# A change to a kernel

A Trainium2 kernel in raw Bass. Each change is traced through the code before it is run; then its result is given, and at the end why.

## The inputs

From the reference program:

~~~python
D_MODEL = 1024
BATCH = 1
SEQ = 256
DEPTH = 1
GRID_W = 64
CTX_LEN = 256
N_MIXERS = 2
M_HEADS = 4
M_DV = D_MODEL // M_HEADS
M_DK = M_DV // 2
M_CHUNK = 128
M_PROJ = 2 * M_HEADS * M_DK + 2 * M_HEADS * M_DV + 4 * M_HEADS
F_GROUPS = 8
F_GROUP_DIM = D_MODEL // F_GROUPS
FFN_DIM = 2816
CONV_W = 3
EPS = 1e-6
PLE_DIM = 256
MIX_WIDTH = D_MODEL
GDN_WIDTH = D_MODEL // 2
GDN_HEAD_DIM = 128
GDN_HEADS = GDN_WIDTH // GDN_HEAD_DIM
FOX_WIDTH = MIX_WIDTH - GDN_WIDTH
FOX_HEAD_DIM = 64
FOX_HEADS = FOX_WIDTH // FOX_HEAD_DIM
CONV_WIDTH = 4
CHUNK = 64
Q_BLOCK = 128
D_FF = -(-8 * D_MODEL // (3 * 256)) * 256
IN_SIZES = [3 * GDN_WIDTH, GDN_WIDTH, GDN_HEADS, GDN_HEADS, 3 * FOX_WIDTH, FOX_HEADS]
D_IN = sum(IN_SIZES)
IN_SPLITS = [sum(IN_SIZES[:i + 1]) for i in range(len(IN_SIZES) - 1)]
_drawn_inputs = setup_inputs
def setup_inputs(seed=0):
    out = dict(first_inputs(seed))
    for name, value in second_inputs(seed + 1).items():
        if name != "x":
            out[name + "_2"] = value
    return out
def setup_inputs(seed=0):
    import zlib
    import numpy as np
    out = dict(_drawn_inputs(seed))
    spreads = {}
    factors = {'ffn_conv_b': 6.832, 'ple_norm_w_2': 4.374}
    for name, (base, spread) in spreads.items():
        noise = np.random.default_rng([zlib.crc32(name.encode()), seed]).standard_normal(out[name].shape)
        drawn = base * np.exp(spread * noise) if base else spread * noise
        out[name] = __import__('jax').numpy.asarray(drawn.astype(out[name].dtype))
    for name, factor in factors.items():
        out[name] = (out[name] * factor).astype(out[name].dtype)
    return out
~~~

## The kernel

This version passes the check below. Parts that the changes do not touch are left out, as marked.

~~~python
from contextlib import ExitStack
import concourse.bass as bass
from concourse import mybir
F32 = mybir.dt.float32
F32R = mybir.dt.float32r
ALU = mybir.AluOpType
ACT = mybir.ActivationFunctionType
AX_X = mybir.AxisListType.X
P = 128
T = 256
TT = T // P
D = 1024
KD = D // P
ADA_BANKS = (0, 1, 0, 5)
NB = 512
# ... lines 16 to 18 left out
MH, DK, DV = 4, 128, 256
FF = 2816
KF = FF // P
PAIRS = KF // 2
ROUND = 3
ROUNDS = PAIRS // ROUND
GRID_W = 64
GH, GD = 4, 128
# ... lines 27 to 32 left out
NORM_BANKS = {"norm2": (6, 7, 2, 3), "norm3": (2, 3, 4, 5), "norm4": (4, 5, 6, 7), "norm5": (4, 5, 6, 7)}
# ... lines 34 to 36 left out
def plan_groups(I):
    groups, split, at = [], [], {}
    def add(w, k0, nk, c0, ncol, consumer="split"):
# ... lines 40 to 80 left out
        tiles("gdn", w_in, 2 * j * P)
# ... lines 82 to 92 left out
        tiles("gate_up", I["w_gate_up_2"][0], 2 * j * P)
        tiles("gate_up", I["w_gate_up_2"][0], FF + 2 * j * P)
# ... lines 95 to 101 left out
def two_blocks(nc, I, out):
    groups, split, at = plan_groups(I)
# ... lines 104 to 106 left out
    with ExitStack() as ctx:
        sems = {}
        def S(name):
            if name not in sems:
                sems[name] = ctx.enter_context(nc.semaphore(name))
            return sems[name]
        FAMILY = {
            "ss": (("norm1", 4), ("head", 8), ("post1", 8), ("post2", 8), ("gdn", 8), ("norm4", 4), ("norm5", 4),
                   ("final", 4)),
            "rstd": (("norm1", 2), ("head", 4), ("post1", 4), ("post2", 4), ("gdn", 2), ("norm4", 2), ("norm5", 2),
                     ("final", 2)),
            "t0_done": (("mix_out", 1), ("down", 1), ("att_out", 1), ("ple_g", 1)),
            "diag": (("norm1", 4), ("norm2", 2), ("norm3", 2), ("norm4", 2), ("norm5", 2)),
        }
# ... lines 121 to 128 stand in the diff
        def base(kind, name):
            before = 0
            for stage, n in FAMILY[kind]:
                if stage == name:
                    return before
                before += n
        def sb(scope, name, shape, dt=F32):
            return scope.enter_context(nc.sbuf_tensor(name, shape, dt))
        ps = ctx.enter_context(nc.psum_tensor("ps", [P, 8, NB], F32))
# ... lines 138 to 141 left out
        full = sb(ctx, "full", [P, KD, T])
        yg = full[:].rearrange("p k t -> p (k t)").rearrange("p (t n) -> p t n", t=TT)
        h_hi = sb(ctx, "h_hi", [P, KD, T], F32R)
        h_lo = sb(ctx, "h_lo", [P, KD, T], F32R)
# ... lines 146 to 151 left out
        diag = sb(ctx, "diag", [P, 2 * TT, P])
# ... lines 153 to 156 left out
        for name, src in VEC:
# ... lines 158 to 162 left out
        def pcol(name, k):
            return cols[:, bass.ds(col[name] + k, 1)]
# ... lines 165 to 168 left out
        mod2 = sb(ctx, "mod2", [P, 2 * KD])
        mhalf = sb(ctx, "mhalf", [P, 16])
        ss = sb(ctx, "ss", [P, 64])
        rstd = sb(ctx, "rstd", [P, 64])
# ... lines 173 to 177 left out
        with ExitStack() as b1:
            gp1 = sb(b1, "gp1", [P, D])
            gp2 = sb(b1, "gp2", [P, D])
# ... lines 181 to 183 left out
            with ExitStack() as mx:
# ... lines 185 to 213 left out
                bias = sb(mx, "bias", [P, 2, NB])
# ... lines 215 to 235 left out
        with ExitStack() as b2:
# ... lines 237 to 241 left out
            mix = qk_n[:].rearrange("p a t n -> p (a t n)").rearrange("p (t n) -> p t n", t=TT)
# ... lines 243 to 291 left out
        hi_ready, lo_ready, group_used = S("hi_ready"), S("lo_ready"), S("group_used")
# ... lines 293 to 295 left out
            return raw[:, g % RING, :nk * ncol].rearrange("p (k n) -> p k n", k=nk)
        def part_view(part, s):
            _, nk, ncol, _ = groups[split[s]]
# ... lines 299 to 308 stand in the diff
                step(ROUNDS, u)
        def chained(eng, name):
            count = [0]
            def link(ins):
                count[0] += 1
                ins.then_inc(S(name), 1)
                eng.wait_ge(S(name), count[0])
            return link
        def first_pairs():
            for two in (0, 2):
                for part, whole in ((h_hi, full), (c_hi, cfull)):
# ... lines 320 to 323 left out
        def _(sp):
# ... lines 325 to 336 left out
            def loads(name, w, halves):
                def step(r, u):
                    starts = [h + 2 * P * (ROUND * r + u) for h in halves]
                    if r is not ROUNDS:
                        for c0 in starts:
                            sp.lower_val(4 * c0)
                    for half, c0 in enumerate(starts):
                        s, later = in_round(at[name][2 * u + half], r)
                        sp.wait_ge(lo_ready, s - RING + 1 + 2 * ROUND * later)
                        sp.dma_start(raw_view(split[s]), w[:, bass.ds(c0, 2 * P)].rearrange("(k p) n -> p k n", p=P))\
                            .then_inc(raw_in[split[s] % RING], 16)
                rounds(sp, step)
            first, last = split[at["up"][0]], split[at["up"][-1]]
# ... lines 350 to 365 left out
        def _(pool):
# ... lines 367 to 373 left out
                pool.tensor_tensor(rstd[:, c0:c0 + n], s, mhalf[:, 0:n], ALU.pow).then_inc(S("rstd"), 1)
# ... lines 375 to 442 left out
            def post_norm(post, norm):
                for t in range(TT):
                    pool.wait_ge(S("ss"), base("ss", post) + 3 * (t + 1))
                    rms_scale(post, SS[post] + t, 1, halves=True)
                    pool.wait_ge(S("ss"), base("ss", post) + 3 * (t + 1) + 2)
                    rms_scale(norm, SS[norm] + t, 1, halves=True)
# ... lines 449 to 496 left out
            for t in range(TT):
                pool.wait_ge(S("ss"), base("ss", "gdn") + GH * (t + 1))
# ... lines 499 to 504 left out
        def _(act):
            s_next = [0]
            def hi_until(n):
                while s_next[0] < min(n, n_split):
                    s = s_next[0]
                    raw_arrived(act, split[s])
                    if s >= RING:
                        act.wait_ge(group_used, s - RING + 1)
                    act.copy(part_view(w_hi, s), raw_view(split[s])).then_inc(hi_ready, 1)
                    s_next[0] += 1
            def hi_ahead(s0, r, u):
                s, r = in_round(s0 + 2 * u, r)
                raw_arrived(act, split[s], r)
                act.wait_ge(group_used, s - RING + 1 + 2 * ROUND * r)
                act.copy(part_view(w_hi, s), raw_view(split[s])).then_inc(hi_ready, 1)
            def load(dst, src, sem_name):
                act.dma_start(dst, src).then_inc(S(sem_name), 16)
            n_sums = [0]
            def sum_sq(src, c, width=D):
                n_sums[0] += 1
                act.activation(junk[:, 0:src.shape[-1]], src, ACT.Square, scale=width ** -0.5, accum_out=ss[:, c:c + 1]).then_inc(S("ss"), 1)
                act.wait_ge(S("ss"), n_sums[0])
# ... lines 527 to 533 stand in the diff
                    for t in range(TT):
                        if n == 1 and t == 0:
                            act.wait_ge(S("t0_done"), base("t0_done", product) + 1)
# ... lines 537 to 542 stand in the diff
                hi_until(done + 2)
            def hi_T(name, banks, scale, shift=None, pairs=range(KD // 2)):
                for i in pairs:
                    act.wait_ge(S("tr"), base("tr", name) + i + 1)
                    for k in (2 * i, 2 * i + 1):
                        src = ps[:, banks[i], k % 2 * T:(k % 2 + 1) * T]
                        if shift is None:
                            ins = act.activation(h_hi[:, k, :], src, ACT.Copy, scale=scale(k))
# ... lines 551 to 556 stand in the diff
            act.wait_ge(S("vec_T"), 1)
            act.activation(cpad[:, :, 0:2], ps[:, 7, 0:2 * KD].rearrange("p (c k) -> p k c", c=2), ACT.Silu)\
                .then_inc(S("c_ready"), 1)
            load(ctx_tok, I["ctx"][0].rearrange("(t p) n -> p t n", p=P), "ctx_in")
# ... lines 561 to 572 left out
            for i in range(4):
                act.wait_ge(S("tr"), i + 1)
                act.copy(full[:, 2 * i:2 * i + 2, :], ps[:, 2 + i, :].rearrange("p (k t) -> p k t", k=2)).then_inc(S("x_out"), 1)
# ... lines 576 to 588 left out
            for i, (hi, src, pair) in enumerate(first_pairs()):
                if i == 2:
                    for n in range(4):
                        act.wait_ge(S("tr"), 4 + n + 1)
                        act.copy(cfull[:, 2 * n:2 * n + 2, :], ps[:, 2 + n, :].rearrange("p (k t) -> p k t", k=2))\
                            .then_inc(S("x_out"), 1)
                act.wait_ge(S("full_x" if src is full else "full_c"), 2 * (i // 4) + i % 2 + 1)
                act.copy(hi[:, pair, :], src[:, pair, :]).then_inc(S("hi"), 1)
                if i == 3:
                    hi_until(2)
            act.wait_ge(S("hi"), KD)
# ... lines 600 to 626 left out
            for h in range(MH):
                act.wait_ge(S("qk_T"), h + 1)
                bank = ps[:, 5 + h % 2, :]
# ... lines 630 to 673 left out
            for h in range(MH):
# ... lines 675 to 677 left out
                    act.copy(mod_sums, ps[:, 2, :]).then_inc(S("mods_out"), 1)
                    act.wait_ge(S("mods_out"), 3)
                    for j in range(4):
                        load(mod_rows[4 * j:4 * j + 4, :], mod_sums[32 * j:32 * j + 1, :].rearrange("o (k p) -> o k p", p=P), "small_in")
# ... lines 682 to 689 stand in the diff
                j = ROUND * r + u
                act.wait_ge(group_used, U0 + 2 * j + 1)
                act.wait_ge(S("act_full"), j + 1)
                for f in range(2):
                    k = 2 * j + f
                    act.activation(cv[:, u, f, :], ps[:, 2 * u, f * T:(f + 1) * T], ACT.Identity,
                                   bias=pcol("conv_b", k), scale=pcol("conv_w", KF + k)).then_inc(S("conv_mid"), 1)
                hi_ahead(U0 + 3, r, u)
                act.wait_ge(S("conv_done"), 2 * j + 2)
                act.activation(cv[:, u], cv[:, u], ACT.Silu).then_inc(S("silu_ready"), 1)
                hi_ahead(U0 + 4, r, u)
                act.wait_ge(S("act_full"), ROUND + j + 1)
# ... lines 702 to 708 stand in the diff
            load(wsm[:, :, 8:16], I["w_in_2"][0][:, f0:f0 + FH].rearrange("(k p) n -> p k n", p=P), "small_in")
# ... lines 710 to 716 stand in the diff
            act.copy(wg_parts[:, :, 0:16], wsm[:]).then_inc(S("wg_hi"), 1)
            def gdn_mid(j, ahead=True):
                s = at["gdn"][j]
                hi_until(s + 3)
                act.wait_ge(group_used, s + 1)
                for f in range(2):
                    act.activation(r5[:, 2 * j + f, :], ps[:, j % 2, f * T:(f + 1) * T], ACT.Copy,
                                   scale=pcol("conv2", 36 + 2 * j + f)).then_inc(S("conv2_mid"), 1)
# ... lines 725 to 734 left out
            act.activation(sp2[:], sp2[:], ACT.Exp, scale=-1.0).then_inc(S("gate_exp"), 1)
# ... lines 736 to 738 left out
            act.activation(sp2[:], sp2[:], ACT.Ln, bias=ones[:, 0:1]).then_inc(S("gate_ln"), 1)
            def fsum_out(i):
                act.wait_ge(S("fsum_mm"), i + 1)
                act.activation(neg_c[:, 2 * i:2 * i + 2, :], ps[:, 7, :].rearrange("p (b t) -> p b t", b=2), ACT.Copy,
                               scale=-1.0).then_inc(S("neg_c_out"), 1)
# ... lines 744 to 748 left out
            def fox_evac(m):
                s, j = at["fox"][m], FOX_ORDER[m]
                hi_until(s + 3)
                act.wait_ge(group_used, s + 1)
# ... lines 753 to 755 left out
            def bank_out(dst, bank, want, func=None):
                if func is None:
                    act.copy(dst, ps[:, bank, :]).then_inc(S(want), 1)
# ... lines 759 to 834 left out
            between = (lambda: v_out(1), lambda: fox_evac(2), lambda: fox_evac(3), lambda: z_out(0), lambda: z_out(1), None)
# ... lines 836 to 857 left out
            def mix_hi(i):
                act.wait_ge(S("tr"), base("tr", "mix") + i + 1)
                k = 2 * MIX_PAIRS[i]
                dst, src = h_hi[:, k:k + 2, :], ps[:, 2 + i, :].rearrange("p (f t) -> p f t", f=2)
                if i < 2:
                    act.copy(dst, src).then_inc(S("hi"), 1)
                else:
                    act.activation(dst, src, ACT.Copy, scale=pcol("gdn_norm", 0)).then_inc(S("hi"), 1)
# ... lines 866 to 871 left out
            for t in range(TT):
                act.wait_ge(S("o_mm"), t + 1)
                for h in range(GH):
                    sum_sq(ps[:, (0, 6)[t], h * GD:(h + 1) * GD], SS["gdn"] + GH * t + h, 1)
# ... lines 876 to 887 stand in the diff
                j = ROUND * r + u
                act.wait_ge(group_used, V0 + 2 * j + 1)
                act.wait_ge(S("act_full"), base("act_full", "gate_up") + j + 1)
# ... lines 891 to 894 left out
                act.wait_ge(S("act_full"), base("act_full", "gate_up") + ROUND + j + 1)
                act.copy(act2_hi[:, bass.ds(2 * j, 2), :], actf2[:, u]).then_inc(S("act_hi_ready"), 1)
            rounds(act, gate_up_step)
# ... lines 898 to 904 left out
            act.wait_ge(group_used, at["ple_p"][0] + 1)
# ... lines 906 to 911 left out
            for n in range(2):
                for t in range(TT):
                    i = TT * n + t
                    if t == 1:
                        act.wait_ge(group_used, done + 2 * n)
# ... lines 917 to 923 left out
                    if n == 1:
                        norm_half("final", 16, i, t, n)
                        act.wait_ge(S("rstd"), base("rstd", "final") + t + 1)
# ... lines 927 to 934 left out
        def _(dve):
            link = chained(dve, "dve_chain")
            s_next, a_next = [0], [0]
            def ada2_group():
                i = a_next[0]
                v, n, half = i // 4, i // 2 % 2, i % 2
# ... lines 941 to 953 left out
            def lo_until(n):
                while s_next[0] < min(n, n_split):
# ... lines 956 to 959 left out
                    dve.tensor_tensor(part_view(w_lo, s), raw_view(split[s]), part_view(w_hi, s).bitcast(F32),
                                      ALU.subtract).then_inc(lo_ready, 1)
                    s_next[0] += 1
            def lo_ahead(s0, r, u):
                s, r = in_round(s0 + 2 * u, r)
                dve.wait_ge(hi_ready, s + 1 + 2 * ROUND * r)
                dve.tensor_tensor(part_view(w_lo, s), raw_view(split[s]), part_view(w_hi, s).bitcast(F32),
                                  ALU.subtract).then_inc(lo_ready, 1)
            def lo_part(lo, src, hi, want):
                dve.tensor_tensor(lo, src, hi.bitcast(F32), ALU.subtract).then_inc(S(want), 1)
            def transposed(name, banks, scale, shift=None, pairs=range(KD // 2)):
                for k in range(2 * pairs.start, 2 * pairs.stop):
                    dve.wait_ge(S("hi"), base("hi", name) + k // 2 * 2 + 2)
                    src, hi = ps[:, banks[k // 2], k % 2 * T:(k % 2 + 1) * T], h_hi[:, k, :].bitcast(F32)
                    if shift:
                        link(dve.tensor_scalar(full[:, k, :], src, scale(k), shift(k), ALU.mult, ALU.add))
                        ins = dve.tensor_tensor(h_lo[:, k, :], full[:, k, :], hi, ALU.subtract)
                    else:
                        ins = dve.scalar_tensor_tensor(h_lo[:, k, :], src, scale(k), hi, ALU.mult, ALU.subtract)
                    ins.then_inc(S("hT"), 1)
            def diagonal(name, t, count):
# ... lines 981 to 987 stand in the diff
                    link(dve.tensor_tensor(yg[:, t, c], ps[:, bank0 + 2 * n + t, :], gain[:, c], ALU.mult))
                gained(0, 0, 1)
                gained(0, 1, 2)
                for t in range(TT):
                    gained(1, t, 3 * (t + 1))
                    dve.wait_ge(S("rstd"), base("rstd", post) + 2 * t + 1)
                    for n in range(2):
                        c = slice(n * NB, (n + 1) * NB)
# ... lines 996 to 1002 stand in the diff
                    dve.wait_ge(group_used, at[name][n] + nk)
                    c = slice(n * NB, (n + 1) * NB)
                    for t in range(TT):
                        dve.tensor_tensor(x[:, t, c], x[:, t, c], ps[:, 4 + 2 * n + t, :], ALU.add).then_inc(S("x_upd"), 1)
# ... lines 1007 to 1009 left out
            def first_diagonals(c):
                dve.wait_ge(S("rstd"), c + 1)
                for t in (TT * c, TT * c + 1):
                    dve.tensor_scalar(diag[:, t, :], ident[:], rstd[:, t:t + 1], None, ALU.mult).then_inc(S("diag"), 1)
# ... lines 1014 to 1027 left out
            def modulation(half):
                dve.wait_ge(S("ada_T"), 3 + half)
                k = slice(half * KD // 2, (half + 1) * KD // 2)
                by_v = mod[:].rearrange("p (v k) c -> p v k c", v=2)
                bias = cols[:, col["ada_b"]:col["ada_b"] + 2 * KD].rearrange("p (v k) -> p v k", v=2)
# ... lines 1033 to 1035 left out
                gain = cols[:, col["pre_mix"]:col["pre_mix"] + KD][:, k].unsqueeze(2).to_broadcast([P, KD // 2, 2])
                dve.scalar_tensor_tensor(by_v[:, 1, k, :], by_v[:, 1, k, :], 1.0, gain, ALU.add, ALU.mult)\
                    .then_inc(S("mod_ready"), 1)
                dve.wait_ge(S("mod_ready"), half + 1)
# ... lines 1040 to 1112 left out
            def weigh_scores(h):
                dve.wait_ge(S("score_mm"), h + 1)
                bank = (4, 7)[h % 2]
# ... lines 1116 to 1161 left out
            def times_gate(bank, gp):
                for n in range(2):
                    c = slice(n * NB, (n + 1) * NB)
                    dve.tensor_tensor(gp[:, c], gp[:, c], ps[:, bank + n, :], ALU.mult).then_inc(S("mods_out"), 1)
            def gated_head(h):
                dve.wait_ge(S("so_ready"), 4)
                dve.wait_ge(S("rstd"), base("rstd", "head") + h + 1)
# ... lines 1169 to 1185 left out
            transposed("y1", (0, 1, 0, 1), lambda k: pcol("m_norm", k), pairs=range(0, 1))
            gated_head(2)
            head_out(3)
            transposed("y1", (0, 1, 0, 1), lambda k: pcol("m_norm", k), pairs=range(1, 2))
            lo_until(15)
            gated_head(3)
            transposed("y1", (0, 1, 0, 1), lambda k: pcol("m_norm", k), pairs=range(2, MH))
            lo_until(at["mix_out"][1] + 2)
            dve.wait_ge(S("ada_sum"), 3)
            bias2 = cols[:, col["ada_b"] + 3 * KD:col["ada_b"] + 5 * KD]
            link(dve.tensor_tensor(mod2[:], ps[:, 7, 0:2 * KD], bias2, ALU.add))
# ... lines 1197 to 1205 stand in the diff
            lo_until(U0 + 3)
            def up_step(r, u):
                j = ROUND * r + u
                for f in range(2):
# ... lines 1210 to 1213 left out
                    dve.scalar_tensor_tensor(rows[:, :, 1:], src[:, :, :-1], pcol("conv_w", k), rows[:, :, 1:],
                                             ALU.mult, ALU.add).then_inc(S("conv_left"), 1)
                    dve.wait_ge(S("conv_left"), k + 1)
                    dve.scalar_tensor_tensor(rows[:, :, :-1], src[:, :, 1:], pcol("conv_w", 2 * KF + k), rows[:, :, :-1],
                                             ALU.mult, ALU.add).then_inc(S("conv_done"), 1)
                lo_ahead(U0 + 3, r, u)
                dve.wait_ge(S("silu_ready"), j + 1)
                dve.wait_ge(group_used, U0 + 2 * j + 2)
# ... lines 1222 to 1226 left out
            rounds(dve, up_step)
            s_next[0] = U0 + 2 * PAIRS + 3
            lo_until(at["down"][1] + 2)
# ... lines 1230 to 1237 stand in the diff
                dve.wait_ge(S("conv2_mid"), 2 * j + 2)
                for f in (2 * j, 2 * j + 1):
                    for back in (1, 2, 3):
                        src = ps[:, j % 2, (f % 2) * T:(f % 2) * T + T - back]
                        ins = dve.scalar_tensor_tensor(r5[:, f, back:], src, pcol("conv2", 12 * (3 - back) + f),
                                                       r5[:, f, back:], ALU.mult, ALU.add)
# ... lines 1244 to 1246 left out
                lo_until(at["gdn"][j] + 4)
# ... lines 1248 to 1270 left out
            def token_norms(first):
                for i in (first, first + 1):
                    c = SS["l2"] + GH * i
                    dve.wait_ge(S("sq_ready"), i + 1)
                    dve.tensor_reduce(ss[:, c:c + GH], heads(sq[:, i % 2, :]), AX_X, ALU.add).then_inc(S("ss_l2"), 1)
                for i in (first, first + 1):
                    c = SS["l2"] + GH * i
                    dve.wait_ge(S("rstd_l2"), i + 1)
                    dve.tensor_tensor(heads(qk_n[:, i // 2, i % 2, :]), heads(ps[:, TOKEN_BANKS[i], :]),
                                      per_head(rstd[:, c:c + GH]), ALU.mult).then_inc(S("tok_out"), 1)
# ... lines 1281 to 1303 left out
            def bank(b):
# ... lines 1305 to 1380 left out
            def mix_lo(i):
                dve.wait_ge(S("hi"), base("hi", "mix") + i + 1)
# ... lines 1383 to 1386 left out
                else:
                    dve.scalar_tensor_tensor(h_lo[:, pair, :], src, pcol("gdn_norm", 0), h_hi[:, pair, :].bitcast(F32),
                                             ALU.mult, ALU.subtract).then_inc(S("hT"), 1)
# ... lines 1390 to 1393 left out
            dve.tensor_tensor(v_new, u_tok[:, 1, :], ps[:, 6, :], ALU.subtract).then_inc(S("v_new_ready"), 1)
            lo_until(A0 + 3)
            dve.wait_ge(S("z_silu"), TT)
            for t in range(TT):
                dve.wait_ge(S("ss"), base("ss", "gdn") + GH * (t + 1))
                link(dve.tensor_tensor(og[:, t, :], ps[:, (0, 6)[t], :], zs[:, t, :], ALU.mult))
                dve.wait_ge(S("rstd"), base("rstd", "gdn") + t + 1)
                c = SS["gdn"] + GH * t
                dve.tensor_tensor(heads(mix[:, t, 0:GH * GD]), heads(og[:, t, :]), per_head(rstd[:, c:c + GH]), ALU.mult)\
# ... lines 1403 to 1406 left out
            for t in range(TT):
                if t == 0:
                    dve.wait_ge(S("t0_done"), base("t0_done", "att_out") + 1)
                else:
                    dve.wait_ge(group_used, A0 + 4)
# ... lines 1412 to 1421 stand in the diff
                j = ROUND * r + u
                lo_ahead(V0 + 3, r, u)
                dve.wait_ge(S("silu_ready"), PAIRS + j + 1)
                dve.wait_ge(group_used, V0 + 2 * j + 2)
# ... lines 1426 to 1430 left out
            rounds(dve, gate_up_step)
# ... lines 1432 to 1443 left out
            for n in range(2):
                for t in range(TT):
# ... lines 1446 to 1449 left out
                    dve.tensor_tensor(x[:, t, c], x[:, t, c], pgate[:, t, c], ALU.add).then_inc(S("x_upd"), 1)
                    dve.wait_ge(S("x_upd"), 16 + i + 1)
                    dve.tensor_tensor(pgate[:, t, c], x[:, t, c], gp3[:, c], ALU.mult).then_inc(S("gained"), 1)
                    if n == 1:
                        dve.wait_ge(S("gained"), i + 1)
                        dve.wait_ge(S("rstd"), base("rstd", "final") + t + 1)
# ... lines 1456 to 1459 left out
        def _(pe):
# ... lines 1461 to 1465 left out
            def weights(s):
                pe.wait_ge(lo_ready, s + 1)
                return part_view(w_hi, s), part_view(w_lo, s)
            def token_group(s, g0, nk, source, ready=None):
                a_hi, a_lo, t, bank = source
                hi, lo = part_view(w_hi, s), part_view(w_lo, s)
                tok = slice(t * P, (t + 1) * P)
# ... lines 1473 to 1479 left out
            def high_parts(s, g0, sources, name):
                hi, lo = part_view(w_hi, s), part_view(w_lo, s)
                for i, (a_hi, _, t, bank) in enumerate(sources):
                    for j in range(4):
                        k = 4 * (s - g0) + j
                        if i == 0:
                            pe.wait_ge(S("hi"), base("hi", name) + k + 1)
                        tok = slice(t * P, (t + 1) * P)
                        pe.matmul(ps[:, bank, :], a_hi[:, k, tok], hi[:, j, :], start=k == 0, stop=False)
                        pe.matmul(ps[:, bank, :], a_hi[:, k, tok], lo[:, j, :], start=False, stop=False)
            def low_parts(s, g0, source, name):
                _, a_lo, t, bank = source
                hi = part_view(w_hi, s)
                for j in range(4):
                    k = 4 * (s - g0) + j
                    pe.wait_ge(S("hT"), base("hT", name) + k + 1)
                    ins = pe.matmul(ps[:, bank, :], a_lo[:, k, t * P:(t + 1) * P], hi[:, j, :], start=False, stop=k == KD - 1)
                return ins
            def token_block(g0, sources, nk=KD, after_first=None, ready=None, free=None, done=None, tail=None,
# ... lines 1499 to 1501 left out
                for s in together:
# ... lines 1503 to 1512 left out
                    ins.then_inc(group_used, 1)
                    if after_first is not None and s == g0:
                        after_first()
                if tail:
                    for i, source in enumerate(sources):
                        for s in (last - 1, last):
                            weights(s)
                            ins = token_group(s, g0, nk, source, ready)
                            if i == len(sources) - 1:
# ... lines 1522 to 1549 stand in the diff
                    fs_ = slice(f * P, (f + 1) * P)
# ... lines 1551 to 1556 stand in the diff
                    pe.wait_ge(S("diag"), base("diag", name) + t + 1)
                    for k in range(KD):
                        dst = ps[:, NORM_BANKS[name][k // 2], k % 2 * T + t * P:k % 2 * T + (t + 1) * P]
                        ins = pe.matmul(dst, x[:, t, k * P:(k + 1) * P], diag[:, t, :], start=True, stop=True)
                        if t == TT - 1 and k % 2:
                            ins.then_inc(S("tr"), 1)
            def hT(name):
                return lambda k, t: pe.wait_ge(S("hT"), base("hT", name) + k + 1) if t == 0 else None
            def flip(dst, src):
# ... lines 1566 to 1572 left out
            def ada1_group(i):
                n, half = i // 2, i % 2
# ... lines 1575 to 1591 left out
            def first_transposed(c, i):
                if c:
                    pe.wait_ge(S("x_out"), i + 1)
                for k in (2 * i, 2 * i + 1):
                    for t in range(TT):
                        if i == 0 and k == 0:
                            pe.wait_ge(S("diag"), TT * c + t + 1)
                        dst = ps[:, 2 + i, k % 2 * T + t * P:k % 2 * T + (t + 1) * P]
# ... lines 1600 to 1620 left out
            def gates_by_row(i, sides):
                pe.wait_ge(S("wg_lo"), i)
                for c, parts in enumerate(sides):
                    dst = ps[0:32, 4, c * T:(c + 1) * T]
# ... lines 1625 to 1658 left out
            for a in range(2):
                for t in range(TT):
                    for d in range(2):
                        dst = ps[:, 4, 16 * a + 8 * t + 4 * d:16 * a + 8 * t + 4 * d + 4]
# ... lines 1663 to 1733 left out
            def outputs(h):
                pe.wait_ge(S("prob_ready"), 2 * h + 2)
                pe.wait_ge(S("state_out"), 2 * MH)
                for t in range(TT):
                    if h:
                        pe.wait_ge(S("h_sum"), 2 * h - 1 + t)
                    for d in range(2):
                        pr = prob[:, h, d, :]
                        dst = ps[:, 4 + 2 * t + d, 0:DV + 1]
# ... lines 1743 to 1771 left out
            def y_pair(h):
                pe.wait_ge(S("y1_ready"), TT * (h + 1))
                if h >= 2:
                    pe.wait_ge(S("hT"), base("hT", "y1") + 2 * (h - 1))
# ... lines 1776 to 1779 left out
                ins.then_inc(S("tr"), 1)
# ... lines 1781 to 1786 left out
            pe.wait_ge(S("o_done"), 4)
            token_block(at["mix_out"][0], [(*X0, 2), (*X1, 3)], ready=hT("y1"), after_first=lambda: y_pair(MH - 1))
            pe.wait_ge(S("h_sum"), 2 * MH)
# ... lines 1790 to 1801 stand in the diff
                    token_block(at[name][n], [(hi, lo, 0, 4 + 2 * n), (hi, lo, 1, 5 + 2 * n)], nk=KF,
                                ready=lambda k, t: pe.wait_ge(S("act_lo"), base("act_lo", first) + k // 2 + 1) if not n and not t else None,
                                tail="t0_done" if n and name == "down" else None)
                    if n == 0 and before_last is not None:
                        before_last()
            def gate2():
# ... lines 1808 to 1821 stand in the diff
                    ins = flip(ps[:, bank, h * GD:(h + 1) * GD], r5[:, 4 * i + h, t * P:(t + 1) * P])
                ins.then_inc(S("tok_T"), 1)
            def decay_sums():
# ... lines 1825 to 1845 left out
            def fox_tiles(m):
                if m < 2:
                    pe.wait_ge(S("conv2_done"), 8 + 2 * (m + 1))
                elif m == 2:
                    pe.wait_ge(S("fox_v_out"), TT)
# ... lines 1851 to 1857 stand in the diff
            decay_sums()
            forget_sums(0)
            gdn_tiles(3)
# ... lines 1861 to 1864 left out
            gdn_tiles(4)
# ... lines 1866 to 1884 left out
            for a, bank in ((1, 4), (0, 6)):
                for t in range(TT):
                    tok = slice(t * P, (t + 1) * P)
# ... lines 1888 to 1964 left out
            between = (lambda: fox_v_tile(1), lambda: fox_tiles(2), lambda: fox_tiles(3), lambda: z_tile(0),
                       lambda: z_tile(1), None)
            for i in range(len(LEVELS)):
# ... lines 1968 to 1983 left out
                for t in range(TT):
# ... lines 1985 to 1987 left out
                    if i:
                        pe.wait_ge(S("turned"), TT * i + t + 1)
# ... lines 1990 to 2012 left out
            def mix_pair(i):
# ... lines 2014 to 2018 left out
                    pe.wait_ge(S("u_out"), TT)
                for f in range(2):
                    k = 2 * MIX_PAIRS[i] + f
# ... lines 2022 to 2033 stand in the diff
                              (hi[:, kk, :], lo[:, kk, :]), half == 0 and kk == 0, half == 1 and kk == GH - 1)
                if t == TT - 1:
                    ins.then_inc(group_used, 1)
                elif i == 3:
                    ins.then_inc(S("t0_done"), 1)
# ... lines 2039 to 2059 left out
            for h in range(GH):
                hs = slice(h * GD, (h + 1) * GD)
# ... lines 2062 to 2064 left out
            att_out(0, 1)
            att_out(1, 0)
            mix_pair(2)
            mix_pair(3)
# ... lines 2069 to 2077 stand in the diff
                    ins = flip(ps[:, 6, k * T + t * P:k * T + (t + 1) * P], p_tok[:, t, k * P:(k + 1) * P])
            ins.then_inc(S("p_step"), 1)
            second("down2", "gate_up", act2_hi, act2_lo, lambda: pe.wait_ge(S("p_step"), 2))
            pe.wait_ge(S("act_full"), 2 * (ROUND + PAIRS))
            pe.wait_ge(S("p_step"), 4)
            s = at["ple_p"][0]
            hi, lo = weights(s)
            for n in range(2):
                for t in range(TT):
                    for k in range(2):
                        tok, c = slice(t * P, (t + 1) * P), slice(n * NB, (n + 1) * NB)
                        ins = mm3(ps[:, 2 * n + t, :], (p_hi[:, k, tok], p_lo[:, k, tok]), (hi[:, k, c], lo[:, k, c]),
                                  k == 0, k == 1)
            ins.then_inc(group_used, 1)
# ... lines 2092 to 2115 left out
~~~

## The check

Each version is built for the chip and then run in the instruction-level simulator with its race detector on. The run must end, and the outputs must be finite and agree with the reference within bounds. A version can fail by a data race, a semaphore race, a deadlock, NaN or inf, wrong values, a read of memory that it has not written, or a refusal by the build. The simulator fills memory that was never written with NaN and refuses most reads of bytes that still belong to an earlier tile. The race detector takes semaphore waits and drains, with what follows from them, as order. Queue order serves between TensorE's matmuls and transposes, except in the row-tile case below; on another engine it does not order a compute instruction's write after an earlier compute instruction's read, whatever the distance. It also counts as data races, when nothing orders them, two engines on one PSUM bank and 32-partition quadrant, reads included; two matmuls from different row tiles of one tiling mode into one bank and quadrant; and two Pool instructions in which different Q7 cores both read or both write the same 16 partitions, the cores being counted from each operand's start partition. A wait on an engine's compute instruction covers its earlier compute instructions. Most reads of SBUF or PSUM bytes last written under another tensor's name are refused, padding included.

## Change 1, to the kernel above

~~~diff
--- before.py
+++ after.py
@@ -121,8 +121,8 @@
         FAMILY["act_full"] = (("up", ROUND + PAIRS), ("gate_up", ROUND + PAIRS))
         for kind in ("conv_mid", "conv_done", "silu_ready", "act_hi_ready", "act_lo"):
             FAMILY[kind] = (("up", PAIRS), ("gate_up", PAIRS))
-        for kind, n in (("tr", KD // 2), ("hi", KD), ("hT", KD)):
-            FAMILY[kind] = (("norm1", KD), ("y1", n), ("norm2", n), ("norm3", n), ("mix", KD // 2), ("norm4", n),
+        for kind, n, by_tile in (("tr", KD // 2, KD // 2), ("hi", KD, TT * KD), ("hT", KD, TT * KD)):
+            FAMILY[kind] = (("norm1", KD), ("y1", n), ("norm2", by_tile), ("norm3", by_tile), ("mix", KD // 2), ("norm4", by_tile),
                             ("norm5", n))
         SS = {"norm1": 0, "head": 4, "post1": 12, "norm2": 16, "post2": 20, "norm3": 24, "l2": 28, "gdn": 44,
               "norm4": 52, "norm5": 56, "final": 60}
@@ -299,10 +299,15 @@
             return part[:, s % RING, :nk * ncol].rearrange("p (k n) -> p k n", k=nk)
         def raw_arrived(eng, g, r=0):
             eng.wait_ge(raw_in[g % RING], 16 * (g // RING + 1) + 16 * (2 * ROUND // RING) * r)
+        def tile_bank(name, t, k):
+            return ps[:, NORM_BANKS[name][2 * t + k // 4], k % 4 * P:(k % 4 + 1) * P]
         def in_round(s, r):
             return (s + 2 * ROUND * r, 0) if isinstance(r, int) else (s, r)
-        def rounds(eng, step):
-            with eng.Fori(0, ROUNDS) as r:
+        def rounds(eng, step, unrolled=0):
+            for r in range(unrolled):
+                for u in range(ROUND):
+                    step(r, u)
+            with eng.Fori(unrolled, ROUNDS) as r:
                 for u in range(ROUND):
                     step(r, u)
             for u in range(PAIRS - ROUND * ROUNDS):
@@ -527,7 +532,7 @@
             def norm_half(name, updates, i, t, n):
                 act.wait_ge(S("x_upd"), updates + i + 1)
                 sum_sq(x[:, t, n * NB:(n + 1) * NB], SS[name] + TT * n + t)
-            def post_norm(post, norm, product, bank0, updates):
+            def post_norm(post, norm, product, bank0, updates, tile0_hi):
                 for n in range(2):
                     done = at[product][n] + at[product][1] - at[product][0]
                     hi_until(done + 2 - n)
@@ -537,6 +542,8 @@
                         else:
                             act.wait_ge(group_used, done)
                         sum_sq(ps[:, bank0 + 2 * n + t, :], SS[post] + TT * n + t)
+                        if n == t == 1:
+                            tile0_hi()
                         if n == 1:
                             for half in range(2):
                                 norm_half(norm, updates, 2 * t + half, t, half)
@@ -551,6 +558,16 @@
                         else:
                             ins = act.activation(h_hi[:, k, :], src, ACT.Identity, scale=scale(k), bias=shift(k))
                         ins.then_inc(S("hi"), 1)
+            def tile_hi(name, t, scale, shift=None):
+                tok = slice(t * P, (t + 1) * P)
+                for k in range(KD):
+                    act.wait_ge(S("tr"), base("tr", name) + 2 * t + k // 4 + 1)
+                    src = tile_bank(name, t, k)
+                    if shift is None:
+                        ins = act.activation(h_hi[:, k, tok], src, ACT.Copy, scale=scale(k))
+                    else:
+                        ins = act.activation(h_hi[:, k, tok], src, ACT.Identity, scale=scale(k), bias=shift(k))
+                    ins.then_inc(S("hi"), 1)
             load(c_rows[KD:, :], I["c_ctx"].rearrange("(k p) -> k p", p=P), "c_in")
             load(x[:], I["x"][0].rearrange("(t p) n -> p t n", p=P), "x_in")
             act.wait_ge(S("const_ready"), 1)
@@ -682,8 +699,10 @@
                 if h:
                     hi_T("y1", (0, 1, 0, 1), lambda k: pcol("m_norm", k), pairs=range(h - 1, h))
             hi_T("y1", (0, 1, 0, 1), lambda k: pcol("m_norm", k), pairs=range(MH - 1, MH))
-            post_norm("post1", "norm2", "mix_out", 2, 0)
-            hi_T("norm2", NORM_BANKS["norm2"], scale=lambda k: mod2[:, KD + k:KD + k + 1], shift=lambda k: mod2[:, k:k + 1])
+            def norm2_hi(t):
+                tile_hi("norm2", t, lambda k: mod2[:, KD + k:KD + k + 1], lambda k: mod2[:, k:k + 1])
+            post_norm("post1", "norm2", "mix_out", 2, 0, lambda: norm2_hi(0))
+            norm2_hi(1)
             U0 = at["up"][0]
             hi_until(U0 + 3)
             def up_step(r, u):
@@ -702,7 +721,9 @@
                 act.copy(act_hi[:, bass.ds(2 * j, 2), :], actf[:, u]).then_inc(S("act_hi_ready"), 1)
             rounds(act, up_step)
             s_next[0] = U0 + 2 * PAIRS + 3
-            post_norm("post2", "norm3", "down", 4, 4)
+            def norm3_hi(t):
+                tile_hi("norm3", t, lambda k: pcol("attn_norm", k))
+            post_norm("post2", "norm3", "down", 4, 4, lambda: norm3_hi(0))
             load(wsm[:, :, 0:8], I["w_in_2"][0][:, 4 * GH * GD:4 * GH * GD + 2 * GH].rearrange("(k p) n -> p k n", p=P),
                  "small_in")
             f0 = 4 * GH * GD + 2 * GH + 3 * FH * FD
@@ -710,7 +731,7 @@
             load(gprm[:, 0:4], I["dt_bias_2"][0].partition_broadcast(P), "small_in")
             load(gprm[:, 4:8], I["a_log_2"][0].partition_broadcast(P), "small_in")
             load(gprm[:, 8:16], I["fox_f_bias_2"][0].partition_broadcast(P), "small_in")
-            hi_T("norm3", NORM_BANKS["norm3"], lambda k: pcol("attn_norm", k))
+            norm3_hi(1)
             G0 = at["gdn"][0]
             hi_until(G0 + 3)
             act.wait_ge(S("small_in"), 16 * 11)
@@ -876,12 +897,15 @@
             mix_hi(2)
             mix_hi(3)
             hi_until(at["att_out"][0] + 5)
-            for i in range(4):
-                norm_half("norm4", 8, i, i // 2, i % 2)
+            for i in range(2):
+                norm_half("norm4", 8, i, 0, i)
+            tile_hi("norm4", 0, lambda k: pcol("ffn_norm", k))
+            for i in range(2, 4):
+                norm_half("norm4", 8, i, 1, i - 2)
             hi_until(at["att_out"][0] + 6)
             load(p_tok[:], I["p_2"][0, 0].rearrange("(t p) n -> p t n", p=P), "last_in")
             load(gp3[:], I["final_norm_w_2"].partition_broadcast(P), "last_in")
-            hi_T("norm4", NORM_BANKS["norm4"], lambda k: pcol("ffn_norm", k))
+            tile_hi("norm4", 1, lambda k: pcol("ffn_norm", k))
             V0 = at["gate_up"][0]
             hi_until(V0 + 3)
             def gate_up_step(r, u):
@@ -981,7 +1005,19 @@
                 dve.wait_ge(S("rstd"), count)
                 c = SS[name] + t
                 dve.tensor_scalar(diag[:, t, :], ident[:], rstd[:, c:c + 1], None, ALU.mult).then_inc(S("diag"), 1)
-            def post_norm(post, norm, gain, bank0):
+            def tile_lo(name, t, scale, shift=None, ks=range(KD)):
+                tok = slice(t * P, (t + 1) * P)
+                for k in ks:
+                    dve.wait_ge(S("hi"), base("hi", name) + t * KD + k // 4 * 4 + 4)
+                    src = tile_bank(name, t, k)
+                    hi = h_hi[:, k, tok].bitcast(F32)
+                    if shift:
+                        link(dve.tensor_scalar(full[:, k, tok], src, scale(k), shift(k), ALU.mult, ALU.add))
+                        ins = dve.tensor_tensor(h_lo[:, k, tok], full[:, k, tok], hi, ALU.subtract)
+                    else:
+                        ins = dve.scalar_tensor_tensor(h_lo[:, k, tok], src, scale(k), hi, ALU.mult, ALU.subtract)
+                    ins.then_inc(S("hT"), 1)
+            def post_norm(post, norm, gain, bank0, tile0_lo):
                 def gained(n, t, count):
                     dve.wait_ge(S("ss"), base("ss", post) + count)
                     c = slice(n * NB, (n + 1) * NB)
@@ -996,7 +1032,10 @@
                         r = SS[post] + t
                         dve.scalar_tensor_tensor(x[:, t, c], yg[:, t, c], rstd[:, r:r + 1], x[:, t, c], ALU.mult, ALU.add)\
                             .then_inc(S("x_upd"), 1)
+                    if t == 1:
+                        tile0_lo(range(0, 6))
                     diagonal(norm, t, base("rstd", post) + 2 * t + 2)
+                tile0_lo(range(6, KD))
             def residual(name, nk):
                 for n in range(2):
                     lo_until(at[name][n] + nk + 2)
@@ -1197,9 +1236,11 @@
             link(dve.scalar_tensor_tensor(mod2[:, KD:], mod2[:, KD:], 1.0, cols[:, col["pre_ffn"]:col["pre_ffn"] + KD],
                                           ALU.add, ALU.mult))
             lo_until(at["mix_out"][1] + 3)
-            post_norm("post1", "norm2", gp1, 2)
+            def norm2_lo(t, ks=range(KD)):
+                tile_lo("norm2", t, lambda k: mod2[:, KD + k:KD + k + 1], lambda k: mod2[:, k:k + 1], ks)
+            post_norm("post1", "norm2", gp1, 2, lambda ks: norm2_lo(0, ks))
             dve.sem_inc(S("act_full"), ROUND)
-            transposed("norm2", NORM_BANKS["norm2"], lambda k: mod2[:, KD + k:KD + k + 1], lambda k: mod2[:, k:k + 1])
+            norm2_lo(1)
             def up_half(u):
                 return ps[:, 2 * u + 1, :].rearrange("p (f t) -> p f t", f=2)
             U0 = at["up"][0]
@@ -1230,8 +1271,10 @@
             dve.wait_ge(S("ada_sum"), 4)
             times_gate(0, gp2)
             lo_until(at["down"][1] + 6 + 1)
-            post_norm("post2", "norm3", gp2, 4)
-            transposed("norm3", NORM_BANKS["norm3"], lambda k: pcol("attn_norm", k))
+            def norm3_lo(t, ks=range(KD)):
+                tile_lo("norm3", t, lambda k: pcol("attn_norm", k), ks=ks)
+            post_norm("post2", "norm3", gp2, 4, lambda ks: norm3_lo(0, ks))
+            norm3_lo(1)
             G0 = at["gdn"][0]
             def gdn(j):
                 lo_until(at["gdn"][j] + 3)
@@ -1412,10 +1455,12 @@
                 for n in range(2):
                     c = slice(n * NB, (n + 1) * NB)
                     dve.tensor_tensor(x[:, t, c], x[:, t, c], ps[:, OUT_BANKS[n][t], :], ALU.add).then_inc(S("x_upd"), 1)
-            for t in range(TT):
-                diagonal("norm4", t, base("rstd", "norm4") + t + 1)
+                if t == 0:
+                    diagonal("norm4", 0, base("rstd", "norm4") + 1)
+                    tile_lo("norm4", 0, lambda k: pcol("ffn_norm", k))
+            diagonal("norm4", 1, base("rstd", "norm4") + 2)
             dve.sem_inc(S("act_full"), ROUND)
-            transposed("norm4", NORM_BANKS["norm4"], lambda k: pcol("ffn_norm", k))
+            tile_lo("norm4", 1, lambda k: pcol("ffn_norm", k))
             V0 = at["gate_up"][0]
             lo_until(V0 + 3)
             def gate_up_step(r, u):
@@ -1522,28 +1567,10 @@
                                 ins.then_inc(group_used, 1)
                             elif s == last:
                                 ins.then_inc(S("t0_done"), 1)
-            def feature_tiles(s, bank, r=0, ready=None, between=None):
+            def feature_tiles(s, bank, r=0, between=None):
                 s, r = in_round(s, r)
                 pe.wait_ge(lo_ready, s + 1 + 2 * ROUND * r)
                 hi, lo = part_view(w_hi, s), part_view(w_lo, s)
-                if ready is not None:
-                    for f in range(2):
-                        fs_ = slice(f * P, (f + 1) * P)
-                        for k in range(KD):
-                            if f == 0:
-                                pe.wait_ge(S("hi"), base("hi", ready) + k + 1)
-                            dst = ps[:, bank, f * T:(f + 1) * T]
-                            pe.matmul(dst, hi[:, k, fs_], h_hi[:, k, :], start=f == k == 0, stop=False)
-                            pe.matmul(dst, lo[:, k, fs_], h_hi[:, k, :], start=False, stop=False)
-                    for f in range(2):
-                        fs_ = slice(f * P, (f + 1) * P)
-                        for k in range(KD):
-                            if f == 0:
-                                pe.wait_ge(S("hT"), base("hT", ready) + k + 1)
-                            ins = pe.matmul(ps[:, bank, f * T:(f + 1) * T], hi[:, k, fs_], h_lo[:, k, :], start=False,
-                                            stop=f == 1 and k == KD - 1)
-                    ins.then_inc(group_used, 1)
-                    return
                 for f in range(2):
                     if f == 1 and between is not None:
                         between()
@@ -1551,6 +1578,33 @@
                     for k in range(KD):
                         ins = mm3(ps[:, bank, f * T:(f + 1) * T], (hi[:, k, fs_], lo[:, k, fs_]),
                                   (h_hi[:, k, :], h_lo[:, k, :]), k == 0, k == KD - 1)
+                ins.then_inc(group_used, 1)
+            def tile_turned(name, t):
+                pe.wait_ge(S("diag"), base("diag", name) + t + 1)
+                for k in range(KD):
+                    ins = pe.matmul(tile_bank(name, t, k), x[:, t, k * P:(k + 1) * P], diag[:, t, :], start=True, stop=True)
+                    if k % 4 == 3:
+                        ins.then_inc(S("tr"), 1)
+            def tile_products(name, t, s, bank):
+                hi, lo = weights(s)
+                tok = slice(t * P, (t + 1) * P)
+                for k in range(KD):
+                    pe.wait_ge(S("hi"), base("hi", name) + t * KD + k + 1)
+                    for f in range(2):
+                        dst, fs_ = ps[:, bank, f * T + t * P:f * T + (t + 1) * P], slice(f * P, (f + 1) * P)
+                        pe.matmul(dst, hi[:, k, fs_], h_hi[:, k, tok], start=t == f == k == 0, stop=False)
+                        pe.matmul(dst, lo[:, k, fs_], h_hi[:, k, tok], start=False, stop=False)
+                for k in range(KD):
+                    pe.wait_ge(S("hT"), base("hT", name) + t * KD + k + 1)
+                    for f in range(2):
+                        dst, fs_ = ps[:, bank, f * T + t * P:f * T + (t + 1) * P], slice(f * P, (f + 1) * P)
+                        ins = pe.matmul(dst, hi[:, k, fs_], h_lo[:, k, tok], start=False, stop=t == f == 1 and k == KD - 1)
+                return ins
+            def first_group(name, s, bank, turned=0):
+                for t in range(TT):
+                    if t >= turned:
+                        tile_turned(name, t)
+                    ins = tile_products(name, t, s, bank)
                 ins.then_inc(group_used, 1)
             def transposed(name):
                 for t in range(TT):
@@ -1790,12 +1844,15 @@
             pe.wait_ge(S("small_in"), 16 * 6)
             flip(ps[:, 7, 0:2 * KD], mod_rows).then_inc(S("ada_sum"), 1)
             token_block(at["mix_out"][1], [(*X0, 4), (*X1, 5)], tail="t0_done")
-            def ffn(name, norm):
+            def ffn(name, norm, turned=0):
                 def step(r, u):
+                    first = isinstance(r, int) and r == u == 0
+                    if first:
+                        first_group(norm, at[name][0], 0, turned)
                     pe.wait_ge(S("act_full"), base("act_full", name) + ROUND * r + u + 1)
-                    for half in range(2):
-                        feature_tiles(at[name][2 * u + half], 2 * u + half, r, norm if u == half == 0 else None)
-                rounds(pe, step)
+                    for half in range(first, 2):
+                        feature_tiles(at[name][2 * u + half], 2 * u + half, r)
+                rounds(pe, step, 1)
             def second(name, first, hi, lo, before_last=None):
                 pe.wait_ge(S("act_full"), base("act_full", first) + PAIRS + ROUND - 2)
                 for n in range(2):
@@ -1808,14 +1865,12 @@
                 pe.wait_ge(ada2_used, len(ada2))
                 pe.wait_ge(S("act_full"), ROUND + PAIRS)
                 gate_vector(3, 0)
-            transposed("norm2")
             ffn("up", "norm2")
             second("down", "up", act_hi, act_lo, gate2)
-            transposed("norm3")
             def gdn_tiles(j, between=None):
                 if j >= 2:
                     pe.wait_ge(S("conv2_done"), 2 * (j - 1))
-                feature_tiles(at["gdn"][j], j % 2, ready="norm3" if j == 0 else None, between=between)
+                feature_tiles(at["gdn"][j], j % 2, between=between)
             def to_tokens(i, t, bank):
                 pe.wait_ge(S("conv2_silu"), 4 * i + 4)
                 for h in range(GH):
@@ -1851,7 +1906,7 @@
                 else:
                     pe.wait_ge(S("fox_T"), 2 * m)
                 feature_tiles(at["fox"][m], m if m < 2 else 3)
-            gdn_tiles(0)
+            first_group("norm3", at["gdn"][0], 0)
             gates_by_row(2, ((h_hi, h_lo),))
             gdn_tiles(1, between=lambda: gates_by_token(2, TT, "gate_mm"))
             gdn_tiles(2)
@@ -2022,12 +2077,14 @@
                     for t in range(TT):
                         ins = flip(ps[:, 2 + i, f * T + t * P:f * T + (t + 1) * P], mix[:, t, k * P:(k + 1) * P])
                 ins.then_inc(S("tr"), 1)
-            def att_out(i, t):
+            def att_out(i, t, between=None):
                 half, n = i // 2, i % 2
                 k0 = 2 * MIX_PAIRS[2 * half]
                 hi, lo = weights(at["att_out"][0] + i)
                 tok = slice(t * P, (t + 1) * P)
                 for kk in range(GH):
+                    if between is not None and kk == GH // 2:
+                        between()
                     if n == 0 and t == 0 and kk % 2 == 0:
                         pe.wait_ge(S("hT"), base("hT", "mix") + 2 * half + kk // 2 + 1)
                     ins = mm3(ps[:, OUT_BANKS[n][t], :], (h_hi[:, k0 + kk, tok], h_lo[:, k0 + kk, tok]),
@@ -2069,9 +2126,8 @@
             att_out(1, 1)
             for t in range(TT):
                 att_out(2, t)
-                att_out(3, t)
-            transposed("norm4")
-            ffn("gate_up", "norm4")
+                att_out(3, t, (lambda: tile_turned("norm4", 0)) if t else None)
+            ffn("gate_up", "norm4", 1)
             pe.wait_ge(S("last_in"), 32)
             for k in range(2):
                 for t in range(TT):
~~~

### Trace

1. Hunks in order.
   - FAMILY: "hi" and "hT" for norm2, norm3 and norm4 become 16; "tr" stays 4.
   - `tile_bank`: tile t uses `NORM_BANKS[name][2t]` and `[2t+1]`, four k per bank. `rounds` gains `unrolled`.
   - ACT: `post_norm` takes `tile0_hi`; `tile_hi` replaces `hi_T` for norm2, norm3 and norm4.
   - DVE: `tile_lo` (h_lo, and full for norm2) replaces `transposed`; part of it runs inside `post_norm`, or between the two norm4 tiles.
   - PE: `feature_tiles` loses `ready`; `tile_turned`, `tile_products` and `first_group` are added (bank 0). `ffn` unrolls round 0. `att_out(3, 1)` gets tile 0 of norm4 turned at kk = 2.

2. Counts. `tile_turned` increments "tr" at k = 3 and 7, so 4 over two tiles, equal to the family. `tile_hi` increments "hi" 8 times per tile, and DVE increments "hT" 8 times (6 + 2 for the split tile). Both make 16. PE waits `base + t*KD + k + 1`, last 16. y1 keeps 8 and mix keeps 4. The counts agree.

3. Does the norm2 chain deadlock?
   - ACT makes ss 1, 2 (n=0) and 3 (1,0), then `norm_half` 4, 5, then 6 (1,1), then `tile0_hi`.
   - Pool's norm rstd for t=0 needs ss 5. DVE's `diagonal(0)` needs rstd 2. PE turns tile 0 and gives tr 1, 2. ACT goes on.
   - DVE at t=1 needs ss 6, made before `tile0_hi`. It makes x_upd 3, 4, then `tile0_lo(range(0, 6))` needs hi 4 and 8, both from `tile0_hi`.
   - ACT then makes ss 7, 8, Pool gives rstd 4, and DVE does `diagonal(1)` and k = 6, 7. PE gets hT 8, turns tile 1 and continues. There is no cycle.

4. Are the weights there for tile 0? PE now needs lo of the first group before it turns tile 1, and DVE's tile 1 part needs that turn. For norm2, `lo_until(at["mix_out"][1] + 3)` precedes `post_norm`; a block of 8 k in groups of 4 has 2 groups, so this includes U0. ACT's `hi_until(done + 2 - n)` at n=1 reaches U0+1. For norm3, `lo_until(at["down"][1] + 6 + 1)` includes G0 (22 k give 6 groups), with ACT at G0+1. Both are supplied in time.

5. Banks for norm2. Tile 0 is in 6 and 7, tile 1 in 2 and 3. ACT reads bank 6 for k 0..3, and DVE waits `k // 4 * 4 + 4` before bank 6 and 8 before bank 7, so the two never share a bank. Bank 7 was read by the linked mod2 add, before `diag`. Banks 2 and 3 were read by `gained(0, ...)` and by `sum_sq`, both behind diag 2. Bank 0 is written before the act_full wait. Its y1 readers on DVE stand before diag 1, and those on ACT before norm2's "hi". A wait on an engine's compute instruction covers its earlier compute instructions.

6. Banks for norm3. Tile 0 is in 2 and 3, tile 1 in 4 and 5; post2 reads 4 to 7. Bank 4's and 5's reads are before diag 2. Bank 0 held the gate read by `times_gate(0, gp2)`, before `post_norm` on DVE. `gates_by_row` writes bank 4 only after hT 16, when ACT and DVE have read tile 1.

7. Does `full` overwrite `yg` too early? yg[:, 1, :] is full k 4..7. norm2's `tile0_lo` writes full k 0..5 after the x_upd instructions read yg, and DVE queue order does not serve for that. The k=0 write touches yg tile 0, whose readers are covered by the link wait in `gained(1, 1, 6)`. The link wait after k=0 covers x_upd 3 and 4, so k 4 and 5 are ordered. The subtraction reads full after its own link.

8. h_hi and h_lo overwrites. ACT waits "tr", which covers PE's earlier matmuls; DVE waits "hi", which carries that on. For norm4 the turn comes before kk = 2, 3 of `att_out(3, 1)`, but those read tok of tile 1 while the tile 0 parts write columns 0..127. All t=0 reads precede. DVE's mix_lo reads of h_hi precede diag 1.

9. PSUM bits. The Trainium skill's PSUM page says a start clears the bits of the whole bank on the quadrants, and that a matmul without it overwrites where the bit is clear. `start=t == f == k == 0` clears bank 0 once. The other three quarter regions meet clear bits and overwrite, then accumulate. `tile_turned(name, 1)` starts only in its own banks. Starts for different k in one turning bank clear bits but not data, and nothing accumulates there.

10. `rounds(pe, step, 1)`. Round 0: u=0 runs `first_group` in bank 0, then act_full, then `range(True, 2)`, one trip with half=1, bank 1. Middle: r=1, u=0 waits lo_ready s+1+6 and act_full base+4, `first` is False, both halves. Tail: r=3, u=0, 1 are integers, not `first`, 11 pairs in all. Ring slots repeat since six groups make a round, as `2 * ROUND // RING` presupposes. group_used is incremented once per group.

11. act_full. DVE's `sem_inc` of 3 stands before the tile 1 lo parts, which `first_group` waits for. So ACT, released by group_used, finds its act_full wait already met.

12. norm4 chain. `att_out(3, 0)` gives t0_done; DVE makes x_upd 9, 10; ACT sums tile 0; Pool gives rstd 1; DVE gives diag; PE turns within `att_out(3, 1)` and later gives group_used A0+4 for DVE's t=1. Pool's norm4 wait is left out. rstd is counted per tile, and the passing DVE waited for it per t. A Pool wait for all four sums would be a cycle, but no printed line says so.

13. norm4's weights. `tile_products` for tile 0 needs lo_ready A0+5 (V0 = A0+4). Printed DVE lines give `lo_until(A0 + 3)`, and `lo_until(V0 + 3)` only after tile 1. Lines 1403 to 1406 are left out. Group A0+3 must be split there for att_out to finish, so a further call exists; whether it reaches V0 is unseen. ACT's `hi_until(A0 + 5)` does reach it.

14. norm4's banks. Tile 0 goes to 4 and 5 before x_upd of t=1. OUT_BANKS is left out. `att_out` has no wait of its own against a bank, and mix_pair(2) and (3) fill banks 4 and 5 between the att_out calls, so an accumulator started there before them would have been destroyed, and one started there after them, by att_out(1, 1), would have overwritten their data with nothing ordering it behind the reads. That excludes 4 and 5. Bank 0 is written before x_upd of t=1 as well. For (0, 1) it held o_mm data near that point; for (1, 1) the printed lines do not decide it. Tile 1's banks 6 and 7 are behind diag 2, after all x_upd.

15. Operands: [P, 128] slices of h_hi and PSUM, one PSUM input per DVE instruction, pointer scalars of F32. mod2 as ACT's scale and bias is ordered by diag, tr. All legal.

16. Weighing: no printed line yields a fault. The riskiest new access is norm2's early write of full over yg, closed by `link`. What is left is the hidden lo_until before norm4 (deadlock if short), Pool's norm4 wait and OUT_BANKS. The forecast is a pass, with deadlock as the first alternative.

Verdict before the run: it passes the check (chance of passing: 77 in 100).

### Result

The version passed the check. It also gave the right result on a Trainium2 chip.

## Why change 1 passed

A near version failed with a data race:

~~~text
PsumBankConflict: PSUM bank conflict (core 0): DVE READ(ps) and the earlier Activation READ(ps) both use PSUM bank 6, partitions 0-31, and nothing orders them: the earlier instruction is Activation instruction #129 and engine DVE is only synchronized with Activation instructions through #128.
Prior Instruction I-1008 : ACT Activation wait:S[tr]>=13 out=[dt.float32r@h_hi_set+256:[[2048, 128], [1, 128]]] in=[dt.float32@ps_set+3328:[[4096, 128], [1, 128]], dt.float32@mod2_set+1:[[16, 128], [1, 1]], dt.float32@mod2_set+9:[[16, 128], [1, 1]], 0] func=ActivationFunctionType.Identity  update:S[hi]++1
[cut]
~~~

From that version to this one (the hunks that bear on the fault; 2 others are left out):

~~~diff
--- before.py
+++ after.py
@@ -300,4 +300,6 @@
         def raw_arrived(eng, g, r=0):
             eng.wait_ge(raw_in[g % RING], 16 * (g // RING + 1) + 16 * (2 * ROUND // RING) * r)
+        def tile_bank(name, t, k):
+            return ps[:, NORM_BANKS[name][2 * t + k // 4], k % 4 * P:(k % 4 + 1) * P]
         def in_round(s, r):
             return (s + 2 * ROUND * r, 0) if isinstance(r, int) else (s, r)
@@ -560,6 +562,6 @@
                 tok = slice(t * P, (t + 1) * P)
                 for k in range(KD):
-                    act.wait_ge(S("tr"), base("tr", name) + t * KD // 2 + k // 2 + 1)
-                    src = ps[:, NORM_BANKS[name][k // 2], k % 2 * T + t * P:k % 2 * T + (t + 1) * P]
+                    act.wait_ge(S("tr"), base("tr", name) + 2 * t + k // 4 + 1)
+                    src = tile_bank(name, t, k)
                     if shift is None:
                         ins = act.activation(h_hi[:, k, tok], src, ACT.Copy, scale=scale(k))
@@ -1007,6 +1009,6 @@
                 tok = slice(t * P, (t + 1) * P)
                 for k in ks:
-                    dve.wait_ge(S("hi"), base("hi", name) + t * KD + k + 1)
-                    src = ps[:, NORM_BANKS[name][k // 2], k % 2 * T + t * P:k % 2 * T + (t + 1) * P]
+                    dve.wait_ge(S("hi"), base("hi", name) + t * KD + k // 4 * 4 + 4)
+                    src = tile_bank(name, t, k)
                     hi = h_hi[:, k, tok].bitcast(F32)
                     if shift:
@@ -1025,6 +1027,4 @@
                 for t in range(TT):
                     gained(1, t, 3 * (t + 1))
-                    if t == 1:
-                        tile0_lo(range(0, 2))
                     dve.wait_ge(S("rstd"), base("rstd", post) + 2 * t + 1)
                     for n in range(2):
@@ -1582,7 +1583,6 @@
                 pe.wait_ge(S("diag"), base("diag", name) + t + 1)
                 for k in range(KD):
-                    dst = ps[:, NORM_BANKS[name][k // 2], k % 2 * T + t * P:k % 2 * T + (t + 1) * P]
-                    ins = pe.matmul(dst, x[:, t, k * P:(k + 1) * P], diag[:, t, :], start=True, stop=True)
-                    if k % 2:
+                    ins = pe.matmul(tile_bank(name, t, k), x[:, t, k * P:(k + 1) * P], diag[:, t, :], start=True, stop=True)
+                    if k % 4 == 3:
                         ins.then_inc(S("tr"), 1)
             def tile_products(name, t, s, bank):
~~~

The place most likely to break is ACT and DVE reading one turned tile out of PSUM side by side. `tile_lo` waits for `base("hi", name) + t * KD + k // 4 * 4 + 4`, and `tile_bank` puts four k of one tile in a bank. For tile 0 of norm2, DVE opens bank 6 only after ACT's four reads there, and bank 7 only after eight.

The near version waited for `t * KD + k + 1` and read bank `NORM_BANKS[name][k // 2]`. The message's ACT input `ps_set+3328` is bank 6, column 256, and its output `h_hi_set+256` is k = 1 of tile 0. DVE was synchronized only through #128, the k = 0 copy, so its own access was likely the k = 0 read, in the early call `tile0_lo(range(0, 2))`. Columns differ; bank and quadrants are the same.

The rule comes from the check and the message, and the PSUM skill page agrees: ScalarE and VectorE reads of one bank and quadrant collide on trn2. The near version on a chip: not run.

The old layout also kept both tiles of a k pair in one bank. A tile 1 turn would then write where tile 0 is still read, unless every tile 0 read came first. `tile_bank` gives each tile its own banks.

The trace in hindsight. The forecast was right. Step 5 decided it: it quotes `k // 4 * 4 + 4` and finds that ACT and DVE never share bank 6 or 7, which is exactly what the near version lacked. Step 16 ranks the write of `full` over `yg` as riskiest; that risk is real and closed by `link`, but the near run broke at the bank wait.



Steps 12, 13 and 14 rested on left-out lines: Pool's norm4 wait, DVE's `lo_until` before norm4, and `OUT_BANKS`. The pass settles for this check that no cycle arises there and that group V0 is split before tile 0's products. It also settles that no unordered access to bank 0 arises.

To carry over. When a change lets ScalarE and VectorE work through the same PSUM tile in smaller pieces, check that each wait covers all of the other engine's accesses to that bank, not only the piece about to be read. Check too that pieces turned at different times lie in different banks, or that something orders every read of the one against the turn of the other.
